# A change to a kernel

A Trainium2 kernel in raw Bass. Each change is traced through the code before it is run; then its result is given, and at the end why.

## The inputs

From the reference program:

~~~python
D_MODEL = 1024
BATCH = 1
SEQ = 512
DEPTH = 1
N_HEADS = 8
HEAD_DIM = 64
ATTN_WIDTH = N_HEADS * HEAD_DIM
IDX_HEADS = 4
IDX_DIM = 64
TOPK_MAX = 256
Q_BLOCK = 128
POOL_WINDOWS = (2, 4, 8, 16)
POOL_GROUPS = 4
POOL_GROUP_DIM = 128
POOL_WIDTH = POOL_GROUPS * POOL_GROUP_DIM
D_FF = 2816
CONV_WIDTH = 3
EPS = 1e-6
N_MOD = 6
IN_SIZES = (ATTN_WIDTH, ATTN_WIDTH, ATTN_WIDTH,
            IDX_HEADS * IDX_DIM, IDX_DIM, IDX_HEADS,
            POOL_WIDTH,
            D_MODEL, D_MODEL)
IN_TOTAL = sum(IN_SIZES)
kernel_name = "hybrid_dsa_pool_convffn_block"
_drawn_inputs = setup_inputs
def setup_inputs(seed: int = 0) -> dict:
    key = jax.random.key(seed)
    ks = jax.random.split(key, 20)
    f = jnp.float32
    D = D_MODEL
    nrm = lambda k, shape, fan: jax.random.normal(k, shape, f) * (fan ** -0.5)
    return {
        "x": jax.random.normal(ks[0], (BATCH, SEQ, D), f),
        "c": jax.random.normal(ks[1], (BATCH, D), f),
        "w_ada": nrm(ks[2], (DEPTH, D, N_MOD * D), D) * 0.5,
        "b_ada": jax.random.normal(ks[3], (DEPTH, N_MOD * D), f) * 0.02,
        "norm1_g": 1.0 + 0.05 * jax.random.normal(ks[4], (DEPTH, D), f),
        "w_in": nrm(ks[5], (DEPTH, D, IN_TOTAL), D),
        "q_norm_g": 1.0 + 0.05 * jax.random.normal(ks[6], (DEPTH, HEAD_DIM), f),
        "k_norm_g": 1.0 + 0.05 * jax.random.normal(ks[7], (DEPTH, HEAD_DIM), f),
        "w_attn_br": nrm(ks[8], (DEPTH, ATTN_WIDTH, D), ATTN_WIDTH),
        "w_pool_grp": nrm(ks[9], (DEPTH, POOL_GROUPS, POOL_GROUP_DIM, POOL_GROUP_DIM), POOL_GROUP_DIM),
        "pool_scale": 1.0 + 0.1 * jax.random.normal(ks[10], (DEPTH, POOL_WIDTH), f),
        "w_pool_br": nrm(ks[11], (DEPTH, POOL_WIDTH, D), POOL_WIDTH),
        "w_out": nrm(ks[12], (DEPTH, D, D), D),
        "norm2_g": 1.0 + 0.05 * jax.random.normal(ks[13], (DEPTH, D), f),
        "w_up": nrm(ks[14], (DEPTH, D, 2 * D_FF), D),
        "conv_w": nrm(ks[15], (DEPTH, CONV_WIDTH, 2 * D_FF), CONV_WIDTH),
        "conv_b": jax.random.normal(ks[16], (DEPTH, 2 * D_FF), f) * 0.02,
        "w_down": nrm(ks[17], (DEPTH, D_FF, D), D_FF),
    }
def setup_inputs(seed=0):
    import zlib
    import numpy as np
    out = dict(_drawn_inputs(seed))
    spreads = {}
    factors = {'norm1_g': 3.005,
     'q_norm_g': 8.0,
     'k_norm_g': 8.0,
     'pool_scale': 3.569,
     'norm2_g': 3.736,
     'conv_b': 8.0}
    for name, (base, spread) in spreads.items():
        noise = np.random.default_rng([zlib.crc32(name.encode()), seed]).standard_normal(out[name].shape)
        drawn = base * np.exp(spread * noise) if base else spread * noise
        out[name] = __import__('jax').numpy.asarray(drawn.astype(out[name].dtype))
    for name, factor in factors.items():
        out[name] = (out[name] * factor).astype(out[name].dtype)
    return out
~~~

## The kernel

This version passes the check below. Parts that the changes do not touch are left out, as marked.

~~~python
from contextlib import ExitStack
import concourse.bass as bass
from concourse import mybir
F32 = mybir.dt.float32
F32R = mybir.dt.float32r
ALU = mybir.AluOpType
ACT = mybir.ActivationFunctionType
AX_X = mybir.AxisListType.X
P = 128
S, D, FF = 512, 1024, 2816
H, HD = 8, 64
IH = 4
# ... lines 13 to 15 left out
NT = S // P
KD = D // P
KA = H * HD // P
# ... lines 19 to 21 left out
PAD = 16
WU = KD * P
C_Q, C_K, C_V, C_QI, C_KI = 0, 512, 1024, 1536, 1792
C_U = C_KI + HD + IH
C_GA, C_GP = C_U + 512, C_U + 512 + D
# ... lines 27 to 31 left out
NSTAGE = 3
NRING = 3
NBANK = 3
def slope(h):
    return 2.0 ** (-8.0 * (h + 1) / H)
def offset(i):
# ... lines 38 to 45 stand in the diff
def index_steps(n):
    return range(3 * (n - 1), 3 * n) if 1 <= n <= (NT - 1) * IH // 3 else ()
# ... lines 48 to 64 stand in the diff
        self.mods = KD
    def mod(self, j, q):
        self.items.append(("mod", j, q))
        self.mods += 2
        self.last_use.append(("mod", self.mods))
    def load(self, w, columns, k0, k1, names):
        self.items.append(("w", w, columns, k0, k1))
        for part, name in enumerate(names):
            self.units.append((k1 - k0, part))
            self.item_of.append(len(self.items) - 1)
            if name is not None:
                self.unit[name] = len(self.units) - 1
# ... lines 77 to 83 stand in the diff
        self.item_of.append(None)
        self.unit["mg", g] = len(self.units) - 1
        self.opens((("mg", g), "dve"))
    def pair(self, w, kind, m, c0, nk, drain):
        self.load(w, (c0 + m * P,), 0, nk, [(kind, m), (kind, m + 1)])
        self.opens(((kind, m), drain), ((kind, m + 1), drain))
def schedule():
# ... lines 91 to 93 left out
    s.opens((("kw", 0), "dve"))
    for kind, c0, drain in (("q", C_Q, "dve"), ("k", C_K, "act")):
# ... lines 96 to 103 stand in the diff
        if m % 2 == 0:
            s.items.append(("w", "in", ((C_U if kind == "u" else C_V) + m * P,), 0, KD))
# ... lines 106 to 108 left out
        s.item_of.append(staged[kind])
        s.unit[kind, m] = len(s.units) - 1
# ... lines 111 to 121 stand in the diff
        s.pair("ab", "ab", 2 * p, 0, KA, "dve")
    for p in range(KD // 2):
# ... lines 124 to 135 left out
def build_layer(nc, x, c, w_ada, b_ada, norm1_g, w_in, q_norm_g, k_norm_g, w_attn_br, w_pool_grp, pool_scale,
                w_pool_br, w_out, norm2_g, w_up, conv_w, conv_b, w_down, out):
    sch = schedule()
    drained_count = []
    so_far = {"act": 0, "dve": 0}
    for who in sch.drains:
        so_far[who] += 1
        drained_count.append((who, so_far[who]))
# ... lines 144 to 153 left out
    with ExitStack() as ctx:
# ... lines 155 to 165 left out
        stage = place("stage", [P, NSTAGE, 2 * WU], F32)
# ... lines 167 to 171 left out
        csil = place("csil", [P, KD], F32)
        qgain = place("qgain", [P, 1], F32)
        mod = place("mod", [P, 6 * KD], F32)
        gs = place("gs", [P, 2, KD], F32)
        invn = place("invn", [P, PAD], F32)
# ... lines 177 to 186 left out
        hT = place("hT", [P, 2, KD, S], F32R)
# ... lines 188 to 190 left out
        def arena(name, shape, dt, kb):
            return place(name, shape, dt, base + int(kb * K1))
# ... lines 193 to 197 left out
        ada_first = [[place(f"ada{q}_{j}", [P, 2, D], F32,
                            hT_at + n * 8 * K1 if n < 4 else base + (36, 44, 52, 64)[n - 4] * K1)
                      for j, n in enumerate((2 * q, 2 * q + 1))] for q in range(KD // 2)]
        qT = arena("qT", [P, 2, KA, S], F32R, 0)
        kT = arena("kT", [P, 2, KA, S], F32R, 16)
# ... lines 203 to 210 stand in the diff
        wiT = arena("wiT", [P, S], F32, 84)
        cap = arena("cap", [P, P], F32, 86.5)
        dsel = arena("dsel", [P, NPAIRS], F32, 88)
        iscore = arena("iscore", [P, NPAIRS - P], F32, 93)
        work = arena("work", [P, NPAIRS - P], F32, 97.5)
        relu = arena("relu", [P, 2, S], F32, 102)
        kroot = arena("kroot", [P, 2, S], F32, 80)
# ... lines 218 to 231 stand in the diff
        merged = arena("merged", [P, 2, KD, S], F32R, 16)
        tga = arena("tga", [P, 2, S], F32, 88)
# ... lines 234 to 236 left out
        ya = arena("ya", [P, 2, S], F32, 88)
        yb = arena("yb", [P, 2, S], F32, 92)
# ... lines 239 to 244 stand in the diff
        x_in = sem("x_in")
        wgrp_in = sem("wgrp_in")
        ada_in = [[sem(f"ada_in{q}_{j}") for j in range(2)] for q in range(KD // 2)]
        stage_in = [sem(f"stage_in{n}") for n in range(NSTAGE)]
# ... lines 249 to 251 left out
        high = sem("high")
        low = sem("low")
        used = sem("used")
        drained = {"act": sem("drained_act"), "dve": sem("drained_dve")}
# ... lines 256 to 268 left out
        mod_sum = sem("mod_sum")
# ... lines 270 to 272 left out
        mod_col = sem("mod_col")
# ... lines 274 to 283 left out
        kroot_t = sem("kroot_t")
# ... lines 285 to 297 left out
        v_lo = sem("v_lo")
# ... lines 299 to 302 left out
        p_hi = sem("p_hi")
        p_lo = sem("p_lo")
# ... lines 305 to 309 left out
        prob_ok = sem("prob_ok")
        prob_t = sem("prob_t")
# ... lines 312 to 319 stand in the diff
        m_hi = sem("m_hi")
        m_lo = sem("m_lo")
# ... lines 322 to 330 left out
        class Progress:
            def __init__(self, eng, step):
                self.eng, self.step, self.n, self.last = eng, step, {}, None
            def did(self, ins, signal=None):
                signal = self.step if signal is None else signal
                self.n[id(signal)] = self.n.get(id(signal), 0) + 1
                ins.then_inc(signal, 1)
                self.last = (signal, self.n[id(signal)])
                return self.last
            def settle(self, mark=None):
# ... lines 341 to 355 stand in the diff
        for n, item in enumerate(sch.items):
            slot_total[n % NSTAGE] += 16 * (len(item[2]) if item[0] == "w" else 1)
            landed.append(slot_total[n % NSTAGE])
        def await_item(eng, n):
            eng.wait_ge(stage_in[n % NSTAGE], landed[n])
        def unit_source(n):
            nk, part = sch.units[n]
            item = sch.item_of[n]
            if item is None:
                return wgrp[:, part:part + 1, :]
            slot = stage[:, item % NSTAGE, :]
# ... lines 367 to 375 left out
        def _(sp):
            def load_item(n):
                item = sch.items[n]
                if n >= NSTAGE:
                    kind, count = sch.last_use[n - NSTAGE]
                    sp.wait_ge({"mod": mod_sum, "unit": low}[kind], count)
                slot = stage[:, n % NSTAGE, :]
                if item[0] == "mod":
                    _, j, q = item
                    sp.dma_start(slot.rearrange("p (k n) -> p k n", k=2), ada[:, 2 * q:2 * q + 2, j * D:(j + 1) * D]
                                 ).then_inc(stage_in[n % NSTAGE], 16)
                    return
                _, w, columns, k0, k1 = item
                if len(columns) == 2:
                    for part, c0 in enumerate(columns):
                        sp.dma_start(slot[:, part * WU:(part + 1) * WU].rearrange("p (k n) -> p k n", n=P),
                                     weights[w][:, k0:k1, c0:c0 + P]).then_inc(stage_in[n % NSTAGE], 16)
# ... lines 393 to 430 left out
        def _(pool):
# ... lines 432 to 451 left out
            def low_parts(upto):
                while summed[0] < upto:
                    n = summed[0]
                    pool.wait_ge(high, n + 1)
                    if n >= NRING:
                        pool.wait_ge(used, n - NRING + 1)
                    pool.tensor_tensor(unit_split(n, 1), unit_source(n), unit_split(n, 0).bitcast(F32),
                                       ALU.subtract).then_inc(low, 1)
                    summed[0] += 1
            adds = [0]
            def window_sums(g):
                pool.wait_ge(drained["act"], drained_count[sch.chunk["u", g]][1])
                if g:
                    pool.wait_ge(p_ok, g)
                if g < 2:
                    pool.memset(u[g][:, 0:PAD], 0.0).then_inc(pad_ok, 1)
                    pool.wait_ge(pad_ok, g + 1)
                src, have = u[g % 2], 1
                while have < WINDOWS[g]:
# ... lines 471 to 479 left out
                        ins.then_inc(w_step, 1)
                        adds[0] += 1
# ... lines 482 to 488 stand in the diff
                pool.tensor_tensor(kT[:, 1, m, :], knorm[:, m % 2, :], kT[:, 0, m, :].bitcast(F32),
# ... lines 490 to 515 stand in the diff
            me = Progress(act, act_step)
            made = [0]
            def high_parts(upto):
                while made[0] < min(upto, len(sch.units)):
# ... lines 520 to 522 left out
                    else:
                        await_item(act, sch.item_of[n])
                    if n >= NRING:
                        act.wait_ge(used, n - NRING + 1)
                        act.wait_ge(low, n - NRING + 1)
                    me.did(act.activation(unit_split(n, 0), unit_source(n), ACT.Copy), high)
                    made[0] += 1
            def chunk(name):
# ... lines 531 to 578 left out
            for n in range(2 * KA):
                kind, m = ("q", n) if n < KA else ("k", n - KA)
# ... lines 581 to 589 left out
                else:
                    me.did(act.activation(kraw[:, m, :], bank(name)[:, :], ACT.Copy), drained["act"])
                for k in index_steps(n)[2:]:
                    index_relu(k)
            def v_high(m):
                act.wait_ge(v_t, m + 1)
                me.did(act.activation(vS[:, :, 2 * m:2 * m + 2, 0, :],
                                      PT[m % 2][:, :].rearrange("p (t h d) -> p t h d", t=NT, h=2), ACT.Copy), v_hi)
            def v_raw(m):
                chunk(("v", m))
                if m >= 2:
                    act.wait_ge(v_t, m - 1)
                me.did(act.activation(vraw[:, m % 2, :], bank(("v", m))[:, :], ACT.Copy), drained["act"])
            def mixed(g):
                name = ("mg", g)
                chunk(name)
                me.did(act.activation(mix[:, 0, g, :], bank(name)[:, :], ACT.Copy,
                                      scale=vec[:, V_POOL + g:V_POOL + g + 1]), part_hi)
            def k_spread(m):
                src = stat[:, 2, :].rearrange("p (t h) -> p t h", h=2 * H)[:, :, H + 2 * m:H + 2 * m + 2]
                if m == 0:
                    act.wait_ge(qk_inv, 1)
                if m >= 2:
                    act.wait_ge(kroot_t, m - 1)
# ... lines 614 to 618 left out
            def u_raw(g):
                chunk(("u", g))
                if g >= 2:
                    act.wait_ge(p_ok, g - 1)
# ... lines 623 to 631 stand in the diff
            u_raw(1)
            pooled_high(0)
# ... lines 634 to 636 left out
            k_high(0)
# ... lines 638 to 652 stand in the diff
                if t == 0:
# ... lines 654 to 659 left out
            def gate(n):
                chunk(("ga", n))
                if n >= 2:
# ... lines 663 to 675 stand in the diff
                    h, i = step_of(t)
# ... lines 677 to 684 left out
                if 2 <= t < STEPS + 2:
                    n = (step_of(t - 2)[1] + 1) * P
                    act.wait_ge(prob_t, t - 1)
                    if t == 2:
                        act.wait_ge(k_lo, KA)
# ... lines 690 to 700 stand in the diff
                        me.did(act.activation(ypool[:, name[1], :], bank(name)[:, :], ACT.Tanh, scale=0.5),
# ... lines 702 to 707 stand in the diff
                me.did(act.activation(merged[:, 0, m, :], msum[:, m % 2, :], ACT.Copy, scale=0.5), m_hi)
# ... lines 709 to 743 left out
            for m in range(0, KD, 2):
                for n in range(sch.unit["dn", m] - 4, sch.unit["dn", m] + 2):
                    act.wait_ge(used, n + 1)
# ... lines 747 to 753 left out
        def _(dve):
# ... lines 755 to 757 left out
            def vectors():
# ... lines 759 to 761 left out
                me.did(copy_of(conv[:, P:(TAPS + 1) * 2 * KF], OB[:, 2 * P:(TAPS + 1) * 2 * KF + P]))
                me.settle()
                me.did(dve.tensor_scalar(qgain[:, :], vec[:, V_Q:V_Q + 1], HD ** -0.5, None, ALU.mult), vecs)
                dve.wait_ge(consts, 11)
                me.did(dve.reciprocal(invn[:, :], invn[:, :]))
            def mod_rows(j, q):
                if j == 1:
                    dve.wait_ge(ada_in[q][j], 16)
                    slot = ada_first[q][j][:, :, :].rearrange("p k n -> p (k n)")
                else:
                    item = sch.items.index(("mod", j, q))
                    await_item(dve, item)
                    slot = stage[:, item % NSTAGE, :]
                for r in range(2):
                    k = 2 * q + r
                    rows_k = slot[:, r * D:(r + 1) * D]
                    if k == 0:
                        if j > 1:
                            dve.wait_ge(mod_col, j - 1)
                        me.did(dve.tensor_scalar(macc[:, :], rows_k, csil[:, 0:1], None, ALU.mult), mod_sum)
                    else:
                        dve.wait_ge(mod_sum, KD * (j - 1) + k)
                        me.did(dve.scalar_tensor_tensor(out=macc[:, :], in0=rows_k, scalar=csil[:, k:k + 1],
                                                        in1=macc[:, :], op0=ALU.mult, op1=ALU.add), mod_sum)
            def mod_vector(j):
                if j == 0:
                    dve.wait_ge(mod_turn, 1)
                    src = banks[2][:, 0:KD]
                else:
                    dve.wait_ge(mod_col, j)
                    src = (SC[0] if j == 2 else OB)[:, MC:MC + KD]
# ... lines 793 to 838 left out
            def low_of(out_ap, full, hi, signal):
                me.did(dve.tensor_tensor(out_ap, full, hi.bitcast(F32), ALU.subtract), signal)
# ... lines 841 to 867 left out
            def top_rounds(n):
                for _ in range(n):
                    src = work if rounds[0] else iscore
                    me.settle()
                    found = [me.did(dve.max(top8[:, i, :], row_of(src, i))) for i in range(1, NT)]
                    for i in range(1, NT):
                        me.settle(found[i - 1])
                        me.did(dve.match_replace(out=row_of(work, i), in_to_replace=top8[:, i, :],
                                                 in_values=row_of(src, i), imm_value=TAKEN))
                    rounds[0] += 1
            for n in range(2 * KA):
                for k in index_steps(n)[:2]:
                    index_sum(k)
                if n < KA:
                    dve.wait_ge(part_hi, 4 + n + 1)
                    me.did(dve.scalar_tensor_tensor(out=qT[:, 1, n, :], in0=bank(("q", n))[:, :], scalar=qgain[:, 0:1],
                                                    in1=qT[:, 0, n, :].bitcast(F32), op0=ALU.mult, op1=ALU.subtract),
                           drained["dve"])
                for k in index_steps(n)[2:]:
                    index_sum(k)
            top_rounds(6)
            dve.wait_ge(sq_used, 2 * KA)
            me.did(dve.tensor_scalar(stat[:, 0, :], OB[:, 0:NT * 2 * H], 1.0 / HD, EPS, ALU.mult, ALU.add), qk_mean)
            def v_low(m):
                dve.wait_ge(v_hi, m + 1)
                low_of(vS[:, :, 2 * m:2 * m + 2, 1, :], PT[m % 2][:, :].rearrange("p (t h d) -> p t h d", t=NT, h=2),
                       vS[:, :, 2 * m:2 * m + 2, 0, :], v_lo)
            def mixed(g):
                dve.wait_ge(part_hi, 4 + KA + g + 1)
                me.did(dve.scalar_tensor_tensor(out=mix[:, 1, g, :], in0=bank(("mg", g))[:, :],
                                                scalar=vec[:, V_POOL + g:V_POOL + g + 1], in1=mix[:, 0, g, :].bitcast(F32),
# ... lines 899 to 915 stand in the diff
                if m >= 2:
# ... lines 917 to 930 left out
            pool_mean(1)
# ... lines 932 to 943 stand in the diff
                me.did(dve.tensor_scalar(dsel[:, offset(i):offset(i + 1)], row_of(work, i), TAKEN_BELOW, BIG,
                                         ALU.is_gt, ALU.mult))
            me.settle()
# ... lines 947 to 964 stand in the diff
                    dve.wait_ge(linear, t + 1)
# ... lines 966 to 972 left out
                if 1 <= t < STEPS + 1:
# ... lines 974 to 977 left out
                    me.did(dve.tensor_scalar(prob[:, (t - 1) % 2, 0:n], prob[:, (t - 1) % 2, 0:n],
                                             sinv[:, t - 1:t], None, ALU.mult), prob_ok)
                if 2 <= t < STEPS + 2:
# ... lines 981 to 991 stand in the diff
                    dve.wait_ge(drained["act"], drained_count[sch.chunk["gp", m]][1])
# ... lines 993 to 1001 stand in the diff
                me.did(dve.scalar_tensor_tensor(out=merged[:, 1, m, :], in0=msum[:, m % 2, :], scalar=0.5,
                                                in1=merged[:, 0, m, :].bitcast(F32), op0=ALU.mult, op1=ALU.subtract),
                       m_lo)
            for m in range(KD):
# ... lines 1006 to 1008 left out
                dve.wait_ge(drained["act"], drained_count[sch.chunk["ga", m]][1])
                if m >= 2:
                    dve.wait_ge(m_lo, m - 1)
                me.did(dve.scalar_tensor_tensor(out=msum[:, m % 2, :], in0=tga[:, m % 2, :], scalar=1.0,
                                                in1=bank(("ab", m))[:, :], op0=ALU.add, op1=ALU.mult), drained["dve"])
# ... lines 1014 to 1019 left out
            for m in range(KD):
# ... lines 1021 to 1023 left out
                me.did(dve.scalar_tensor_tensor(out=xT[:, m, :], in0=bank(("wo", m))[:, :],
                                                scalar=mod[:, 2 * KD + m:2 * KD + m + 1], in1=xT[:, m, :],
                                                op0=ALU.mult, op1=ALU.add), drained["dve"])
# ... lines 1027 to 1033 left out
            def first_taps(kind, m, y):
                col = m if kind == "ua" else KF + m
                dve.wait_ge(y_tap, 2 * m + (1 if kind == "ua" else 2))
# ... lines 1037 to 1061 left out
        def _(pe):
# ... lines 1063 to 1077 left out
            def product(name, rhs):
                await_bank(pe, name)
                high_products(sch.unit[name], bank(name), rhs)
                low_products(sch.unit[name], bank(name), rhs)
# ... lines 1082 to 1156 left out
            def index_dot(n):
# ... lines 1158 to 1163 left out
                for a, b in THREE:
                    mm = pe.matmul(SC[n % 2][:, 0:(i + 1) * P], qiT[r, a, h // 2, i * P:(i + 1) * P],
                                   kiT[r, b, 0:(i + 1) * P], start=(a, b) == (0, 0), stop=a == 1)
                mm.then_inc(i_dot, 1)
            def squares(n):
# ... lines 1169 to 1171 left out
                for t in range(NT):
                    mm = pe.matmul(OB[:, t * 2 * H + 2 * n:t * 2 * H + 2 * n + 2], sq[:, n % 2, t * P:(t + 1) * P],
                                   halves[:, :], start=True, stop=True)
                mm.then_inc(sq_used, 1)
# ... lines 1176 to 1192 left out
            def v_turn(m):
                pe.wait_ge(drained["act"], drained_count[sch.chunk["v", m]][1])
                if m >= 2:
                    pe.wait_ge(v_lo, m - 1)
                for t in range(NT):
                    mm = pe.transpose(PT[m % 2][:, t * P:(t + 1) * P], vraw[:, m % 2, t * P:(t + 1) * P], ident[:, :])
                mm.then_inc(v_t, 1)
            def k_turn(m):
# ... lines 1201 to 1203 left out
                for t in range(NT):
                    mm = pe.transpose(SC[m % 2][:, t * P:(t + 1) * P], kroot[:, m % 2, t * P:(t + 1) * P], ident[:, :])
# ... lines 1206 to 1212 stand in the diff
            product(("u", 2), hT)
            k_turn(0)
            k_turn(1)
            product(("u", 3), hT)
# ... lines 1217 to 1227 stand in the diff
                    r = slice((h % 2) * HD, (h % 2 + 1) * HD)
                    if t % (2 * NT) == 0:
                        pe.wait_ge(k_lo, h // 2 + 1)
                    if t < 2:
                        pe.wait_ge(kn_ok, KA)
# ... lines 1233 to 1237 left out
                    for a, b in THREE:
                        mm = pe.matmul(SC[t % 2][:, 0:(i + 1) * P], qT[r, a, h // 2, i * P:(i + 1) * P],
                                       kT[r, b, h // 2, 0:(i + 1) * P], start=(a, b) == (0, 0), stop=a == 1)
                    mm.then_inc(score, 1)
                if 2 <= t < STEPS + 2:
# ... lines 1243 to 1246 left out
                    for j in range(i + 1):
                        mm = pe.transpose(PT[t % 2][:, j * P:(j + 1) * P], prob[:, t % 2, j * P:(j + 1) * P],
                                          ident[:, :])
                    mm.then_inc(prob_t, 1)
                if filler(t):
                    name, part = filler(t)
                    if part == "high":
                        await_bank(pe, name)
                    (high_products if part == "high" else low_products)(
                        sch.unit[name], bank(name), mix if name[0] == "pb" else hT)
# ... lines 1257 to 1271 stand in the diff
                    if m:
                        product(("ga", n), hT)
                if m == 0:
                    pe.wait_ge(pair_lo, NPAIR)
                for n in (m, m + 1):
                    product(("ab", n), qT)
            def token_squares(m):
# ... lines 1279 to 1281 left out
                for t in range(NT):
                    mm = pe.matmul(OB[:, m * NT + t:m * NT + t + 1], sq2[:, m % 2, t * P:(t + 1) * P], ones[:, 0:1],
                                   start=True, stop=True)
                mm.then_inc(x2_sum, 1)
# ... lines 1286 to 1301 left out
            def out_turn(m):
                pe.wait_ge(drained["dve"], drained_count[sch.chunk["dn", m]][1])
                if m >= 2:
                    pe.wait_ge(out_ok, m - 1)
                for t in range(NT):
                    mm = pe.transpose(PT[m % 2][:, t * P:(t + 1) * P], xT[:, m, t * P:(t + 1) * P], ident[:, :])
# ... lines 1308 to 1326 left out
def kernel(**inputs):
# ... lines 1328 to 1333 left out
    for name in _INS:
        a = _np.ascontiguousarray(inputs[name])
        arrays[f"in_{name}_dram"] = a
        args.append(nc.dram_tensor(f"in_{name}_dram", a.shape, _mybir.dt.from_np(a.dtype), kind="ExternalInput").ap())
    for i, (shape, dtype) in enumerate(_OUTS):
        dt = _mybir.dt.from_np(_np.dtype(dtype))
        args.append(nc.dram_tensor(f"out_{i}_dram", shape, dt, kind="ExternalOutput").ap())
# ... lines 1341 to 1344 left out
~~~

## The check

Each version is built for the chip and then run in the instruction-level simulator with its race detector on. The run must end, and the outputs must be finite and agree with the reference within bounds. A version can fail by a data race, a semaphore race, a deadlock, NaN or inf, wrong values, a read of memory that it has not written, or a refusal by the build. The simulator fills memory that was never written with NaN and refuses most reads of bytes that still belong to an earlier tile.

## Change 1, to the kernel above

~~~diff
--- before.py
+++ after.py
@@ -38,8 +38,9 @@
     return i * (i + 1) // 2 * P
 NPAIRS = offset(NT)
 STEPS = NT * H
-SLOTS = STEPS + 5
+SLOTS = STEPS + 4
 ORDER = (0, 3, 1, 2)
+FILLERS = (("gp", 0), ("gp", 1), ("pb", 0), ("gp", 2), ("pb", 1), ("gp", 3), ("pb", 2), ("pb", 3))
 MC, WC = 480, NT * 2 * H
 MOD2_SLOT = STEPS // 2 + 2
 ROW_LOADS = 11
@@ -48,17 +49,18 @@
 def step_of(t):
     return t // NT, ORDER[t % NT]
 def filler(t):
-    if t < STEPS:
-        p, n = divmod(t // 2, 4)
-        return ("gp" if n < 2 else "pb", 2 * p + n % 2), "low" if t % 2 else "high"
-    return {STEPS: (("ga", 0), "high"), STEPS + 1: (("ga", 0), "low"),
-            STEPS + 3: (("ga", 1), "high"), STEPS + 4: (("ga", 1), "low")}.get(t)
+    if t >= STEPS:
+        return ("ga", (t - STEPS) // 2), "low" if t % 2 else "high"
+    kind, p = FILLERS[t // 4]
+    return (kind, 2 * p + t // 2 % 2), "low" if t % 2 else "high"
 class Schedule:
     def __init__(self):
         self.items = []
         self.units = []
         self.unit = {}
         self.chunk = {}
+        self.bank = []
+        self.before = []
         self.drains = []
         self.last_use = []
         self.item_of = []
@@ -77,7 +79,12 @@
         self.last_use.append(("unit", len(self.units)))
     def opens(self, *named):
         for name, drain in named:
-            self.chunk[name] = len(self.chunk)
+            n = len(self.chunk)
+            banks = NBANK - 1 if name[0] in ("gp", "pb") or name in (("mg", NT - 1), ("ga", 0), ("ga", 1)) else NBANK
+            b = (self.bank[-1] + 1) % banks if n else 0
+            self.before.append(max((k for k in range(n) if self.bank[k] == b), default=None))
+            self.bank.append(b)
+            self.chunk[name] = n
             self.drains.append(drain)
     def group(self, g):
         self.units.append((1, g))
@@ -96,8 +103,8 @@
         for m in range(0, KA, 2):
             s.pair("in", kind, m, c0, KD, drain)
     staged = {}
-    for kind, m in (("u", 0), ("u", 1), ("u", 2), ("u", 3), ("v", 0), ("mg", 0), ("v", 1), ("mg", 1), ("v", 2),
-                    ("mg", 2), ("v", 3), ("mg", 3)):
+    for kind, m in (("u", 0), ("u", 1), ("u", 2), ("u", 3), ("v", 0), ("v", 1), ("mg", 0), ("v", 2), ("mg", 1),
+                    ("v", 3), ("mg", 2)):
         if kind == "mg":
             s.group(m)
             continue
@@ -111,11 +118,20 @@
         s.opens(((kind, m), "act"))
         if m % 2:
             s.last_use[staged[kind]] = ("unit", len(s.units))
-    for p in range(KD // 2):
-        s.pair("in", "gp", 2 * p, C_GP, KD, "act")
-        s.mod(2 + p // 2, 2 * (p % 2))
-        s.pair("pb", "pb", 2 * p, 0, KA, "dve")
-        s.mod(2 + p // 2, 2 * (p % 2) + 1)
+    for n, (kind, p) in enumerate(FILLERS):
+        if kind == "gp":
+            s.items.append(("w", "in", (C_GP + 2 * p * P,), 0, KD))
+            for half in range(2):
+                s.units.append((KD, half))
+                s.item_of.append(len(s.items) - 1)
+                s.unit["gp", 2 * p + half] = len(s.units) - 1
+                s.opens((("gp", 2 * p + half), "act"))
+                if n == 0 and half == 0:
+                    s.group(NT - 1)
+            s.last_use.append(("unit", len(s.units)))
+        else:
+            s.pair("pb", "pb", 2 * p, 0, KA, "dve")
+        s.mod(2 + n // 4, n % 4)
     for p in range(KD // 2):
         s.pair("in", "ga", 2 * p, C_GA, KD, "act")
         s.mod(4, p)
@@ -203,8 +219,8 @@
         vS = arena("vS", [P, NT, H, 2, HD], F32R, 32)
         kraw = arena("kraw", [P, KA, S], F32, 48)
         sq = arena("sq", [P, 2, S], F32, 56)
-        dist = arena("dist", [P, S], F32, 76)
-        wgrp = arena("wgrp", [P, KA, P], F32, 78)
+        dist = arena("dist", [P, S], F32, 78)
+        wgrp = arena("wgrp", [P, KA, P], F32, 62)
         qiT = arena("qiT", [P, 2, 2, S], F32R, 64)
         kiT = arena("kiT", [P, 2, S], F32R, 72)
         vraw = arena("vraw", [P, 2, S], F32, 93)
@@ -218,14 +234,13 @@
         knorm = arena("knorm", [P, 2, S], F32, 84)
         u = [arena(f"u{n}", [P, PAD + S], F32, 64 + 2.0625 * n) for n in range(2)]
         wsum = [arena(f"wsum{n}", [P, PAD + S], F32, 68.125 + 2.0625 * n) for n in range(2)]
-        pmean = arena("pmean", [P, S], F32, 72.25)
-        pooled = arena("pooled", [P, 2, S], F32R, 103)
+        pmean = [arena(f"pmean{n}", [P, S], F32, 72.25 + 2 * n) for n in range(2)]
+        pooled = [arena(f"pooled{n}", [P, 2, S], F32R, (103, 80)[n]) for n in range(2)]
         mix = arena("mix", [P, 2, KA, S], F32R, 48)
         ypool = arena("ypool", [P, KD, S], F32, 64)
         pT = arena("pT", [P, 2, 2, S], F32R, 80)
         logit = arena("logit", [P, 2, S], F32, 93)
         prob = arena("prob", [P, 2, S], F32, 97)
-        araw = arena("araw", [P, S], F32, 101)
         macc = arena("macc", [P, D], F32, 103)
         nrm = arena("nrm", [P, 2, S], F32, 97)
         diag = arena("diag", [P, NT, P], F32, 101)
@@ -239,6 +254,7 @@
         ost = arena("ost", [P, 2, NT, P], F32, 96)
         banks = [ctx.enter_context(nc.psum_tensor(f"bank{n}", [P, S], F32)) for n in range(8)]
         SC, PT, OB = banks[3:5], banks[5:7], banks[7]
+        HEADS = (OB, banks[2])
         def sem(name):
             return ctx.enter_context(nc.semaphore(name))
         rows_in = sem("rows_in")
@@ -312,8 +328,6 @@
         pt_hi = sem("pt_hi")
         pt_lo = sem("pt_lo")
         pv_ok = sem("pv_ok")
-        head_lo = sem("head_lo")
-        head_ok = sem("head_ok")
         pair_hi = sem("pair_hi")
         pair_lo = sem("pair_lo")
         m_ok = sem("m_ok")
@@ -341,15 +355,16 @@
                 signal, n = mark or self.last
                 self.eng.wait_ge(signal, n)
         def bank(name):
-            return banks[sch.chunk[name] % NBANK]
+            return banks[sch.bank[sch.chunk[name]]]
         def await_chunk(eng, name):
             eng.wait_ge(used, sch.unit[name] + 1)
         def await_drained(eng, name):
             who, n = drained_count[sch.chunk[name]]
             eng.wait_ge(drained[who], n)
         def await_bank(eng, name):
-            if sch.chunk[name] >= NBANK:
-                who, n = drained_count[sch.chunk[name] - NBANK]
+            before = sch.before[sch.chunk[name]]
+            if before is not None:
+                who, n = drained_count[before]
                 eng.wait_ge(drained[who], n)
         landed = []
         slot_total = [0] * NSTAGE
@@ -482,7 +497,7 @@
                     src, have = dst, 2 * have
             def pooled_low(g):
                 pool.wait_ge(p_hi, g + 1)
-                pool.tensor_tensor(pooled[:, 1, :], pmean[:, :], pooled[:, 0, :].bitcast(F32),
+                pool.tensor_tensor(pooled[g % 2][:, 1, :], pmean[g % 2][:, :], pooled[g % 2][:, 0, :].bitcast(F32),
                                    ALU.subtract).then_inc(p_lo, 1)
             def k_low(m):
                 pool.wait_ge(k_hi, m + 1)
@@ -490,26 +505,42 @@
                                    ALU.subtract).then_inc(k_lo, 1)
             def through(name):
                 low_parts(sch.unit[name] + 1)
+            def mod_rows(j, q):
+                item = sch.items.index(("mod", j, q))
+                await_item(pool, item)
+                for r in range(2):
+                    k = 2 * q + r
+                    rows_k = stage[:, item % NSTAGE, r * D:(r + 1) * D]
+                    pool.wait_ge(mod_sum, KD * (j - 1) + k)
+                    if k == 0:
+                        if j == 2:
+                            pool.wait_ge(used, sch.unit["mg", 2] + 1)
+                        pool.wait_ge(mod_col, j - 1)
+                        pool.tensor_scalar(macc[:, :], rows_k, csil[:, 0:1], None, ALU.mult).then_inc(mod_sum, 1)
+                    else:
+                        pool.scalar_tensor_tensor(out=macc[:, :], in0=rows_k, scalar=csil[:, k:k + 1], in1=macc[:, :],
+                                                  op0=ALU.mult, op1=ALU.add).then_inc(mod_sum, 1)
             through(("u", 2))
             window_sums(0)
             through(("u", 3))
             pooled_low(0)
             window_sums(1)
+            k_low(0)
             through(("v", 0))
-            k_low(0)
+            k_low(1)
+            pooled_low(1)
             window_sums(2)
-            k_low(1)
-            through(("mg", 0))
+            through(("v", 1))
             k_low(2)
             k_low(3)
-            through(("mg", 1))
-            pooled_low(1)
-            through(("v", 2))
             window_sums(3)
-            through(("mg", 2))
+            through(("v", 3))
             pooled_low(2)
-            through(("mg", 3))
+            through(("gp", 0))
             pooled_low(3)
+            for n, (kind, p) in enumerate(FILLERS):
+                through((kind, 2 * p + 1))
+                mod_rows(2 + n // 4, n % 4)
             low_parts(len(sch.units))
         @block.scalar
         def _(act):
@@ -623,9 +654,9 @@
                 me.did(act.activation(u[g % 2][:, PAD:PAD + S], bank(("u", g))[:, :], ACT.Copy), drained["act"])
             def pooled_high(g):
                 act.wait_ge(p_ok, g + 1)
-                if g:
-                    act.wait_ge(used, sch.unit["mg", g - 1] + 1)
-                me.did(act.activation(pooled[:, 0, :], pmean[:, :], ACT.Copy), p_hi)
+                if g >= 2:
+                    act.wait_ge(used, sch.unit["mg", g - 2] + 1)
+                me.did(act.activation(pooled[g % 2][:, 0, :], pmean[g % 2][:, :], ACT.Copy), p_hi)
             u_raw(0)
             act.wait_ge(qk_mean, 1)
             me.did(act.activation(stat[:, 1, :], stat[:, 0, :], ACT.Sqrt), qk_root)
@@ -638,15 +669,18 @@
             k_spread(2)
             k_high(1)
             k_spread(3)
+            pooled_high(1)
             u_raw(3)
             k_high(2)
+            v_raw(0)
             k_high(3)
-            for g in range(KA):
-                v_raw(g)
+            for g in range(KA - 1):
+                v_raw(g + 1)
+                v_high(g)
                 mixed(g)
-                if g < KA - 1:
-                    pooled_high(g + 1)
-                v_high(g)
+                if g < 2:
+                    pooled_high(g + 2)
+            v_high(KA - 1)
             def alibi_terms(t):
                 h, i = step_of(t)
                 n = (i + 1) * P
@@ -663,13 +697,10 @@
                     act.wait_ge(m_ok, n - 1)
                 me.did(act.activation(tga[:, n % 2, :], bank(("ga", n))[:, :], ACT.Tanh, scale=0.5), drained["act"])
             for t in range(SLOTS):
-                if t >= 7 and t % NT == 3:
-                    h = t // NT - 1
-                    act.wait_ge(pv_ok, NT * (h + 1))
-                    if h % 2 == 0 and h:
-                        act.wait_ge(pair_lo, h // 2)
-                    r = (h % 2) * HD
-                    me.did(act.activation(araw[r:r + HD, :], OB[HD:P, :], ACT.Copy), head_lo)
+                if t >= 11 and t % (2 * NT) == 3:
+                    m = t // (2 * NT) - 1
+                    act.wait_ge(pv_ok, 2 * NT * (m + 1))
+                    me.did(act.activation(qT[:, 0, m, :], HEADS[m % 2][:, :], ACT.Copy), pair_hi)
                 if t < STEPS:
                     if t + 1 < STEPS:
                         alibi_terms(t + 1)
@@ -690,11 +721,7 @@
                     if t >= 4:
                         act.wait_ge(pv_ok, t - 3)
                     me.did(act.activation(pT[:, t % 2, 0, 0:n], PT[t % 2][:, 0:n], ACT.Copy), pt_hi)
-                if t >= 12 and t % (2 * NT) == NT:
-                    m = t // (2 * NT) - 1
-                    act.wait_ge(head_ok, 2 * m + 2)
-                    me.did(act.activation(qT[:, 0, m, :], araw[:, :], ACT.Copy), pair_hi)
-                if t and filler(t - 1) and filler(t - 1)[1] == "low":
+                if t and filler(t - 1)[1] == "low":
                     name = filler(t - 1)[0]
                     chunk(name)
                     if name[0] == "gp":
@@ -702,6 +729,8 @@
                                drained["act"])
                     if name[0] == "ga":
                         gate(name[1])
+                if t == 2:
+                    mixed(KA - 1)
             gate(1)
             def merged_high(m):
                 act.wait_ge(m_ok, m + 1)
@@ -899,17 +928,17 @@
                                                 op0=ALU.mult, op1=ALU.subtract), drained["dve"])
             def pool_mean(g):
                 window = WINDOWS[g]
-                src, own = wsum[g % 2], u[g % 2]
+                src, own, mean = wsum[g % 2], u[g % 2], pmean[g % 2]
                 dve.wait_ge(w_ok, g + 1)
-                if g:
-                    dve.wait_ge(p_lo, g)
-                me.did(dve.scalar_tensor_tensor(out=pmean[:, window - 1:], in0=src[:, PAD + window - 1:],
+                if g >= 2:
+                    dve.wait_ge(p_lo, g - 1)
+                me.did(dve.scalar_tensor_tensor(out=mean[:, window - 1:], in0=src[:, PAD + window - 1:],
                                                 scalar=1.0 / window, in1=own[:, PAD + window - 1:],
                                                 op0=ALU.mult, op1=ALU.subtract))
-                me.did(dve.tensor_tensor(pmean[:, 0:window - 1], src[:, PAD:PAD + window - 1], invn[:, 0:window - 1],
+                me.did(dve.tensor_tensor(mean[:, 0:window - 1], src[:, PAD:PAD + window - 1], invn[:, 0:window - 1],
                                          ALU.mult))
                 me.settle()
-                me.did(dve.tensor_tensor(pmean[:, 0:window - 1], pmean[:, 0:window - 1], own[:, PAD:PAD + window - 1],
+                me.did(dve.tensor_tensor(mean[:, 0:window - 1], mean[:, 0:window - 1], own[:, PAD:PAD + window - 1],
                                          ALU.subtract), p_ok)
             def k_normed(m):
                 dve.wait_ge(kroot_t, m + 1)
@@ -932,12 +961,14 @@
             top_rounds(1)
             k_normed(2)
             k_normed(3)
+            pool_mean(2)
             top_rounds(2)
-            for g in range(2):
-                mixed(g)
-                pool_mean(g + 2)
-                v_low(g)
-                top_rounds(2)
+            v_low(0)
+            pool_mean(3)
+            mixed(0)
+            top_rounds(1)
+            v_low(1)
+            mixed(1)
             top_rounds(TOPK // 8 - rounds[0])
             me.settle()
             for i in range(1, NT):
@@ -947,18 +978,12 @@
             for i in range(1, NT):
                 me.did(dve.tensor_tensor(dsel[:, offset(i):offset(i + 1)], dsel[:, offset(i):offset(i + 1)],
                                          dist[:, (NT - 1 - i) * P:S], ALU.add), sel_ok)
+            v_low(2)
             mixed(2)
-            v_low(2)
-            mixed(3)
             v_low(3)
             for t in range(SLOTS):
                 if t == MOD2_SLOT:
                     mod_vector(2)
-                if t >= 7 and t % NT == 3:
-                    h = t // NT - 1
-                    dve.wait_ge(head_lo, h + 1)
-                    r = (h % 2) * HD
-                    me.did(dve.tensor_tensor(araw[r:r + HD, :], OB[0:HD, :], araw[r:r + HD, :], ALU.add), head_ok)
                 if t < STEPS:
                     h, i = step_of(t)
                     n = (i + 1) * P
@@ -981,11 +1006,13 @@
                     n = (step_of(t - 2)[1] + 1) * P
                     dve.wait_ge(pt_hi, t - 1)
                     low_of(pT[:, t % 2, 1, 0:n], PT[t % 2][:, 0:n], pT[:, t % 2, 0, 0:n], pt_lo)
-                if t >= 12 and t % (2 * NT) == NT:
+                if t >= 11 and t % (2 * NT) == 3:
                     m = t // (2 * NT) - 1
                     dve.wait_ge(pair_hi, m + 1)
-                    low_of(qT[:, 1, m, :], araw[:, :], qT[:, 0, m, :], pair_lo)
-                if t and filler(t - 1) and filler(t - 1)[1] == "low" and filler(t - 1)[0][0] == "pb":
+                    low_of(qT[:, 1, m, :], HEADS[m % 2][:, :], qT[:, 0, m, :], pair_lo)
+                if t == 2:
+                    mixed(KA - 1)
+                if t and filler(t - 1)[1] == "low" and filler(t - 1)[0][0] == "pb":
                     name = filler(t - 1)[0]
                     m = name[1]
                     await_chunk(dve, name)
@@ -993,9 +1020,6 @@
                     me.did(dve.scalar_tensor_tensor(out=ypool[:, m, :], in0=ypool[:, m, :], scalar=1.0,
                                                     in1=bank(name)[:, :], op0=ALU.add, op1=ALU.mult),
                            drained["dve"])
-                if t % 4 == 3 and t < STEPS:
-                    n = t // 4
-                    mod_rows(2 + n // 4, n % 4)
             mod_vector(3)
             def merged_low(m):
                 dve.wait_ge(m_hi, m + 1)
@@ -1206,7 +1230,7 @@
                 mm.then_inc(kroot_t, 1)
             def group(g):
                 pe.wait_ge(p_lo, g + 1)
-                product(("mg", g), pooled[:, :, :].rearrange("p a (k n) -> p a k n", k=1))
+                product(("mg", g), pooled[g % 2][:, :, :].rearrange("p a (k n) -> p a k n", k=1))
             product(("u", 0), hT)
             squares(2 * KA - 1)
             product(("u", 1), hT)
@@ -1217,11 +1241,13 @@
             k_turn(2)
             product(("v", 0), hT)
             k_turn(3)
-            for g in range(KA):
+            product(("v", 1), hT)
+            for g in range(KA - 1):
+                v_turn(g)
                 group(g)
-                if g < KA - 1:
-                    product(("v", g + 1), hT)
-                v_turn(g)
+                if g < 2:
+                    product(("v", g + 2), hT)
+            v_turn(KA - 1)
             for t in range(SLOTS):
                 if t < STEPS:
                     h, i = step_of(t)
@@ -1257,15 +1283,21 @@
                 if 3 <= t < STEPS + 3:
                     h, i = step_of(t - 3)
                     pe.wait_ge(pt_lo, t - 2)
-                    if (t - 3) % NT == 0 and h:
-                        pe.wait_ge(head_ok, h)
+                    pair, row = h // 2, (h % 2) * HD
+                    if (t - 3) % (2 * NT) == 0:
+                        if pair == 1:
+                            who, n = drained_count[max(k for k in range(sch.chunk["gp", 0]) if sch.bank[k] == 2)]
+                            pe.wait_ge(drained[who], n)
+                        if pair > 1:
+                            pe.wait_ge(pair_lo, pair - 1)
                     for j in range(i + 1):
-                        for part in range(2):
-                            mm = pe.matmul(OB[:, i * P:(i + 1) * P], vS[:, j, h, :, :],
-                                           pT[:, (t - 1) % 2, part, j * P:(j + 1) * P],
-                                           start=j == 0 and part == 0, stop=j == i and part == 1)
+                        for a, b in THREE:
+                            mm = pe.matmul(HEADS[pair % 2][row:row + HD, i * P:(i + 1) * P], vS[:, j, h, a, :],
+                                           pT[:, (t - 1) % 2, b, j * P:(j + 1) * P],
+                                           start=j == 0 and (a, b) == (0, 0), stop=j == i and a == 1)
                     mm.then_inc(pv_ok, 1)
-            pe.wait_ge(head_ok, H)
+                if t == 1:
+                    group(KA - 1)
             mod_columns(3)
             for m in range(0, KD, 2):
                 for n in (m, m + 1):
~~~

### Trace

1. The diff in order.
 - Constants: `SLOTS` 37 to 36; new `FILLERS` order; `filler` covers every slot.
 - `opens`: explicit bank per chunk (`bank`, `before`), with two banks for gp, pb, mg3, ga0, ga1.
 - Schedule: v1 before mg0, and mg3 placed between gp0 and gp1.
 - Arenas: `dist` 76 to 78, `wgrp` 78 to 62, `pmean` and `pooled` doubled (`pooled[1]` at 80), `araw` gone.
 - PSUM: `HEADS = (OB, banks[2])`; `head_lo` and `head_ok` removed.
 - Pool: indexed `pooled_low`, new `mod_rows`, new order.
 - ACT: indexed `pooled_high`, `pooled_high(1)` and `v_raw(0)` earlier, pair copies straight from PSUM, `mixed(KA - 1)` at slot 2.
 - DVE: indexed `pool_mean`, new order, pair lows from PSUM, `mod_rows` calls removed.
 - PE: indexed `group`, v and mg reordered, three-product PV into row halves, `group(KA - 1)` at slot 1.

2. Slots and units. `filler(0)` and `filler(1)` give gp0 high and low; t=2,3 give gp1; t=32..35 give ga0 and ga1. The units are gp0, mg3, gp1, and PE runs gp0 at t=0,1, then `group(KA - 1)` at the end of t=1, then gp1. ACT drains gp0 at t=2, then runs `mixed(KA - 1)`. DVE drains mg3 at t=2. Pool runs `through(("gp", 0))` before `pooled_low(3)`, so p_lo=4 does not depend on mg3. No cycle appears.

3. Banks. Does bank 2 as `HEADS[1]` meet a filler? gp, pb, mg3, ga0 and ga1 use banks 0 and 1. Pair 1 waits for the drain of the last earlier chunk in bank 2, and pairs 2 and 3 wait `pair_lo` 1 and 2. Before ab, PE waits `pair_lo` at `NPAIR`. ga2 and later come after that. `pair_lo` follows `pair_hi` on DVE, which orders the ACT and DVE reads of the bank. Closed.

4. PV accumulation. Outputs are `[row:row + HD]` with row 0 or 64, which are whole quadrants. The Trainium skill's PSUM page says a starting matmul clears the bits of its bank over its own quadrants. The four i groups of one half are finished one after another, and rows 64..127 do not touch rows 0..63. `THREE` is hi·hi first, and the later products accumulate. Closed.

5. `mod_rows` on Pool: `macc`, `csil`, `stage` are all SBUF, so GpSimd may read them. `macc` (103..107) overlaps `pooled[0]` (103..107); the wait on `used` for mg2 covers its last reader, since g=2 is the last even group. Each row waits `mod_sum` KD*(j-1)+k, which orders the chain, and k=0 waits `mod_col`. Closed.

6. Arenas, low part. `mix` is 16 KiB at 48..64, and `mix[:, 1, 3, :]` is 62..64, the new `wgrp`. Its writer is DVE `mixed(3)`, after `part_hi`, after ACT's `chunk(("mg", 3))`; PE used the split copies only after ACT and Pool had read `wgrp`. Closed. `pmean[1]` is 74.25..76.25, clear of `dist` at 78..80. `ypool[:, 7]` at 78..80 is written by the late gp7, after `dist` was consumed for `sel_ok`. Closed as far as the printed lines show.

7. Arenas, 80 KiB. `pooled[1]` is [P, 2, S] at 4 bytes: 4096 bytes, 80..84. `pT` starts at 80; its first ACT write is at t=2 after `act.wait_ge(prob_t, t - 1)`, and PE makes that transpose after `group(3)`. That side closes.
 The other tenant is printed unchanged: `kroot = arena("kroot", [P, 2, S], F32, 80)`, also 80..84. So `pooled[1][:, 0, :]` and `kroot[:, 0, :]` are the same 2048 bytes per partition, and `pooled[1][:, 1, :]` and `kroot[:, 1, :]` likewise.

8. Is `kroot` dead when `pooled_high(1)` writes? ACT order is `k_spread(2)`, `k_high(1)`, `k_spread(3)`, `pooled_high(1)`, `u_raw(3)`. `k_spread(2)` fills half 0 for `k_turn(2)`, which reads `kroot[:, m % 2, ...]` on PE and increments `kroot_t` to 3.
 The waits in front of the write: `k_spread(3)` waits `kroot_t` for m-1 = 2, meaning `k_turn(1)`. `pooled_high(1)` waits only `p_ok` 2, because `if g >= 2` skips the `used` wait. Neither value includes `k_turn(2)`.

9. Could `p_ok` 2 imply `k_turn(2)` indirectly? On DVE, `pool_mean(1)` precedes `top_rounds(1)` and `k_normed(2)`; `k_normed(2)` is the one that waits `kroot_t` 3. `pool_mean(1)` waits `w_ok` 2 from Pool's `window_sums(1)`. Pool comes there through `through(("u", 3))` and `pooled_low(0)`; the low part of u3 waits `used` only for the unit three earlier, u0. `window_sums(1)` waits the drain of u1 and `p_ok` 1. None reaches past u3 on PE, and PE issues `k_turn(2)` after `product(("u", 3), hT)`.

10. Could `k_high(1)` carry it? Its body is left out. Its input is `knorm` half 1, made by `k_normed(1)`, which waits `kroot_t` 2. A wait for `k_normed(1)` reaches `k_turn(1)` only. ACT's high parts are another route: unit n waits `used` n-2, and PE's first `used` count after `k_turn(2)` is v0's, which only mg0 needs (v0, v1, mg0: n = v0+2 waits v0's index). With mg0 at v0+2, `used` >= n-NRING+1 = v0 as a count, which is the completion of u3. So mg0 waits for u3, still before `k_turn(2)`; the previous wording "only mg0 needs" is corrected to v2, the unit after mg0. ACT would have to split v2 before `u_raw(3)` for the order to exist, and the look-ahead in `chunk` is left out; `NRING` = 3 makes that unlikely.

11. Second half. Pool's `pooled_low(1)` writes `pooled[1][:, 1, :]`, the bytes of `kroot[:, 1, :]` that `k_turn(3)` reads after v0. Pool's waits before it are `p_hi` 2, `k_hi` 2 through `k_low(1)`, and `low_parts` for v0, whose `used` wait is u1's count. None covers `k_turn(3)`. Before the change the only pooled buffer sat at 103, away from `kroot`.

12. Remaining: `pool_mean(2)` rewrites `pmean[0]` after `p_lo` 1; `pooled_high(2)` waits mg0's use; `pooled_high(3)` waits mg1's. These close.

13. Weighing. The fault met first is the ACT write of `pooled[1][:, 0, :]` against PE's transpose read of `kroot[:, 0, :]`, with the Pool write of the other half behind it. Engines are ordered only by semaphores, as the Trainium skill's architecture page says, and no printed wait joins these two. A stale or overwritten `kroot` would also give wrong values, but the race detector meets the unordered pair first. The residual doubt is the unprinted bodies of `k_high` and `chunk`. Forecast: a data race in SBUF at 80..84 KiB of the arena.

Verdict before the run: it fails with a data race (chance of passing: 12 in 100).

### Result

The version was refused by the build.

~~~text
ValueError: I-493: Engine Pool is invalid for TensorScalarPtr instruction. Must be DVE. A scalar_tensor_tensor runs only on the Vector engine (DVE), and the compiler refuses the program. Use nc.vector.scalar_tensor_tensor
  line 1373, in kernel: build_layer(nc, *args)
  line 445, in build_layer: @block.gpsimd
  line 543, in _: mod_rows(2 + n // 4, n % 4)
  line 521, in mod_rows: pool.scalar_tensor_tensor(out=macc[:, :], in0=rows_k, scalar=csil[:, k:k + 1], in1=macc[:, :],
~~~

## Trying a fix

The message refuses Pool's `scalar_tensor_tensor`, which only DVE runs. Step 5 closed `mod_rows` on memory access and missed this. In `mod_rows(2, 0)`, r = 0 gives k = 0, whose `tensor_scalar` was traced without complaint; r = 1 gives k = 1 and stops. The added Pool `mod_rows` set it off. The repair forms product and sum in legal Pool instructions: `tensor_scalar` into the staged row, a counted wait, then `tensor_tensor` into `macc`. This keeps the work on Pool. No other printed Pool line has the slip. The refusal also hid the race of steps 8 and 11: `pooled[1]` needs `kroot_t` 3 for its ACT half and 4 for its Pool half. `pooled_high(1)` moves behind `u_raw(3)`, so its wait cannot starve u3.

~~~diff
--- before.py
+++ after.py
@@ -284,4 +284,5 @@
         root_b = sem("root_b")
         mod_sum = sem("mod_sum")
+        mod_scaled = sem("mod_scaled")
         mod_first = sem("mod_first")
         mod_row = sem("mod_row")
@@ -498,4 +499,6 @@
             def pooled_low(g):
                 pool.wait_ge(p_hi, g + 1)
+                if g == 1:
+                    pool.wait_ge(kroot_t, 4)
                 pool.tensor_tensor(pooled[g % 2][:, 1, :], pmean[g % 2][:, :], pooled[g % 2][:, 0, :].bitcast(F32),
                                    ALU.subtract).then_inc(p_lo, 1)
@@ -519,6 +522,7 @@
                         pool.tensor_scalar(macc[:, :], rows_k, csil[:, 0:1], None, ALU.mult).then_inc(mod_sum, 1)
                     else:
-                        pool.scalar_tensor_tensor(out=macc[:, :], in0=rows_k, scalar=csil[:, k:k + 1], in1=macc[:, :],
-                                                  op0=ALU.mult, op1=ALU.add).then_inc(mod_sum, 1)
+                        pool.tensor_scalar(rows_k, rows_k, csil[:, k:k + 1], None, ALU.mult).then_inc(mod_scaled, 1)
+                        pool.wait_ge(mod_scaled, (KD - 1) * (j - 2) + k)
+                        pool.tensor_tensor(macc[:, :], rows_k, macc[:, :], ALU.add).then_inc(mod_sum, 1)
             through(("u", 2))
             window_sums(0)
@@ -670,6 +674,7 @@
             k_high(1)
             k_spread(3)
+            u_raw(3)
+            act.wait_ge(kroot_t, 3)
             pooled_high(1)
-            u_raw(3)
             k_high(2)
             v_raw(0)
~~~

Pool's `mod_rows` then issues only `tensor_scalar` and `tensor_tensor`. `mod_scaled` reaches 7 for j = 2 and 14 for j = 3, matching its waits, and the staged slot is reloaded only after `mod_sum`. The `kroot_t` waits rest on k_turn(2) and k_turn(3), whose units u3 and v0 are split before them, so a cycle is unlikely. No space is added except one semaphore. The large reordering may still hide a third fault in left-out lines, which keeps the odds moderate. Chance of passing: 60 in 100.

The patched version was refused by the build.

~~~text
DOES NOT COMPILE: (Matmult: I-4414)Source Kernel "kernel:"File "kernel.py",line 1300 [INTERNAL_ERROR] [NCC_IXCG864] ISA check failed
 6# 0x000055E687A4959B in bin/walrus_driver
[cut]
~~~

### A second try, on top of the first

The first fault is gone: the whole kernel was traced, Pool's `mod_rows` included, and code generation now refuses another instruction that it hid. The message is cut and names no field, only a Matmult at line 1300. Counted by the hunk header, the new PV matmul stands at 1295, and the first patch added five lines before it. The change set its output to `HEADS[pair % 2][row:row + HD, ...]`, 64 columns wide, with `row` 64 for odd heads; the old one filled `OB` from partition 0. `vS` and `pT` are `F32R`, and the Trainium skill's PSUM page says float32r forces the full column group, which likely cannot start at 64. A repair that keeps the `row` halves must allow outputs that start at partition 64. Reading both operands as `F32` does so and keeps the pair layout; other printed products start at partition 0.

~~~diff
--- before.py
+++ after.py
@@ -1298,6 +1298,7 @@
                     for j in range(i + 1):
                         for a, b in THREE:
-                            mm = pe.matmul(HEADS[pair % 2][row:row + HD, i * P:(i + 1) * P], vS[:, j, h, a, :],
-                                           pT[:, (t - 1) % 2, b, j * P:(j + 1) * P],
+                            mm = pe.matmul(HEADS[pair % 2][row:row + HD, i * P:(i + 1) * P],
+                                           vS[:, j, h, a, :].bitcast(F32),
+                                           pT[:, (t - 1) % 2, b, j * P:(j + 1) * P].bitcast(F32),
                                            start=j == 0 and (a, b) == (0, 0), stop=j == i and a == 1)
                     mm.then_inc(pv_ok, 1)
~~~

With `F32` operands the 64-column product at partition 64 needs only its own half of the column groups, so the refusal should go. The bytes, semaphores and three products stay the same, and the sums are no less exact. The remaining risk is that the ISA check objected to something else, or that the run now shows a race or deadlock in the reordered parts, which has not been simulated yet. Chance of passing: 64 in 100.

The patched version passed the check.

The build now accepts the kernel and the simulated run passes, though not on a chip. That bears out both cures. Pool keeps the rows with one more instruction for each k above 0; PV gives up `F32R` operands, and the `kroot_t` waits put the two writes of `pooled[1]` behind the reads of `kroot`. No run tested those waits alone. DVE's `Progress` still counts only its own `mod_sum` steps, so a `settle()` straight after a later `mod_rows` would wait for too few.

## Why change 1 failed

An engine must have the instruction, whatever memory its operands are in; the first message gives that rule. Before the change the rows were summed on DVE, which protected them. The second rule is inferred from the page cited in the second try and from the passing run, since the cut message names no field: a float32r matmul forces the full column group, so its output cannot start half-way. The old PV product filled all of `OB` from partition 0.

On a chip. The build refuses this version, so no program exists and nothing reaches a chip.

The trace in hindsight. Step 5 went wrong. It opened with "`macc`, `csil`, `stage` are all SBUF, so GpSimd may read them", testing memory access and ordering but not whether the engine has the instruction. The printed code held a hint: every printed `scalar_tensor_tensor` in the starting kernel is issued on `dve`. That is a warning, not proof.

Step 4 closed too early as well. It checked the quadrants and the order of the products, but not whether `F32R` operands may feed an output that starts at partition 64. The second build refused that matmul.

Steps 7 to 11 argued a race between `pooled[1]` and `kroot`, both at 80. The overlap is real on the printed offsets, and no printed wait orders the two. The build stopped first, and the patched version already holds `kroot_t` waits for it, so no run shows the race. Step 13 was therefore wrong to expect the race detector to meet the fault first: its verdict was right that the version fails, but not in the kind of failure. Step 10 corrects its own unit counts: mg0's ring wait reaches only u3, and v2 is the first unit whose wait reaches v0.

To carry over. When a change moves work to another engine or to part of the array, check each instruction for that engine, and its dtype for that output position, not only memory and waits: a `scalar_tensor_tensor` with SBUF operands is still refused on Pool.
